# A change to a kernel

A Trainium2 kernel in Tile. Each change is traced through the code before it is run; then its result is given, and at the end why.

## The inputs

From the reference program:

~~~python
D_MODEL = 1024
BATCH = 1
SEQ = 256
DEPTH = 2
GRID_W = 64
CTX_LEN = 256
BLOCK = 128
WINDOW = 128
ROPE_THETA = 10000.0
EPS = 1e-6
NEG = -1e30
A_HEADS = 8
A_KV = 2
A_HD = 128
B_HEADS = 8
B_KV = 2
B_HD = 128
C_HEADS = 4
C_DK = 256
C_DV = 512
D_FF = 4 * D_MODEL
N_MOD = 6
A_Q = A_HEADS * A_HD
A_KVW = A_KV * A_HD
B_Q = B_HEADS * B_HD
B_KVW = B_KV * B_HD
C_QK = C_HEADS * C_DK
C_V = C_HEADS * C_DV
IN_SIZES = (A_Q, A_KVW, A_KVW, B_Q, B_KVW, B_KVW, C_QK, C_QK, C_V, C_V, D_MODEL, D_MODEL, D_MODEL)
IN_WIDTH = sum(IN_SIZES)
kernel_name = "hybrid_parallel_gqa_window_retention_dit"
_drawn_inputs = setup_inputs
def setup_inputs(seed: int = 0) -> dict:
    key = jax.random.key(seed)
    ks = jax.random.split(key, 24)
    f32 = jnp.float32
    nrm = lambda k, shape, fan: jax.random.normal(k, shape, f32) * (fan ** -0.5)
    gain = lambda k, shape: 1.0 + 0.05 * jax.random.normal(k, shape, f32)
    gamma0 = 1.0 - 2.0 ** (-5.0 - jnp.arange(C_HEADS, dtype=f32))
    base_logit = jnp.log(gamma0) - jnp.log1p(-gamma0)
    return {
        "x": jax.random.normal(ks[0], (BATCH, SEQ, D_MODEL), f32),
        "c": jax.random.normal(ks[1], (BATCH, D_MODEL), f32),
        "ctx": jax.random.normal(ks[2], (BATCH, CTX_LEN, D_MODEL), f32),
        "c_ctx": jax.random.normal(ks[3], (D_MODEL,), f32),
        "w_ada": 0.5 * nrm(ks[4], (DEPTH, D_MODEL, N_MOD * D_MODEL), D_MODEL),
        "b_ada": 0.02 * jax.random.normal(ks[5], (DEPTH, N_MOD * D_MODEL), f32),
        "norm1_g": gain(ks[6], (DEPTH, D_MODEL)),
        "norm2_g": gain(ks[7], (DEPTH, D_MODEL)),
        "w_in": nrm(ks[8], (DEPTH, D_MODEL, IN_WIDTH), D_MODEL),
        "qn_g": gain(ks[9], (DEPTH, A_HD)),
        "kn_g": gain(ks[10], (DEPTH, A_HD)),
        "sink": jax.random.normal(ks[11], (DEPTH, B_HEADS), f32),
        "ret_logit": base_logit + 0.1 * jax.random.normal(ks[12], (DEPTH, 2, C_HEADS), f32),
        "ret_norm_g": gain(ks[13], (DEPTH, C_V)),
        "w_pa": nrm(ks[14], (DEPTH, A_Q, D_MODEL), A_Q),
        "w_pb": nrm(ks[15], (DEPTH, B_Q, D_MODEL), B_Q),
        "w_pc": nrm(ks[16], (DEPTH, C_V, D_MODEL), C_V),
        "w_o": nrm(ks[17], (DEPTH, D_MODEL, D_MODEL), D_MODEL),
        "w_ff1": nrm(ks[18], (DEPTH, D_MODEL, D_FF), D_MODEL),
        "w_ff2": nrm(ks[19], (DEPTH, D_FF, D_MODEL), D_FF),
        "final_g": gain(ks[20], (D_MODEL,)),
    }
def setup_inputs(seed=0):
    import zlib
    import numpy as np
    out = dict(_drawn_inputs(seed))
    spreads = {}
    factors = {'norm1_g': 3.631,
     'qn_g': 8.0,
     'kn_g': 8.0,
     'sink': 64.0,
     'ret_norm_g': 7.444,
     'norm2_g': 3.882}
    for name, (base, spread) in spreads.items():
        noise = np.random.default_rng([zlib.crc32(name.encode()), seed]).standard_normal(out[name].shape)
        drawn = base * np.exp(spread * noise) if base else spread * noise
        out[name] = __import__('jax').numpy.asarray(drawn.astype(out[name].dtype))
    for name, factor in factors.items():
        out[name] = (out[name] * factor).astype(out[name].dtype)
    return out
~~~

## The kernel

This version passes the check below. Parts that the changes do not touch are left out, as marked.

~~~python
import numpy as np
import concourse.bass as bass
import concourse.tile as tile
from concourse import mybir
F32 = mybir.dt.float32
F32R = mybir.dt.float32r
I32 = mybir.dt.int32
AF = mybir.ActivationFunctionType
ALU = mybir.AluOpType
AX = mybir.AxisListType
P = 128
D = 1024
KT = D // P
LAT = 256
CTX = 256
TOK = LAT + CTX
DEPTH = 2
GRID_W = 64
# ... lines 19 to 21 left out
C_HEADS = 4
# ... lines 23 to 25 left out
C_Q, C_K, C_V, C_G = 3072, 4096, 5120, 7168
G_A, G_B, G_C = 9216, 10240, 11264
N_UNITS = DEPTH * 200 + 16 + 32 + 48 + 6
RAW_BUFS = 6
# ... lines 30 to 44 left out
S_N = S_LOGIT + DEPTH * 8
# ... lines 46 to 50 left out
T_N = T_D + 384
class Pair:
    def __init__(self, h, l):
        self.h, self.l = h, l
    def cols(self, a, b):
        return Pair(self.h[:, a:b], self.l[:, a:b])
# ... lines 57 to 63 stand in the diff
        self.units, self.run, self.split, self.need = units, run, split, need
class Builder:
    def __init__(self, tc, stream, xT, cvec, small, tabs, out, pools):
# ... lines 67 to 73 stand in the diff
        self.now = 0
        self.limit = 2
    def s2(self, dt=F32, shape=(128, 512), name="s2"):
        return self.pool.tile(list(shape), dt, tag="s2", name=name)
    def p4(self, shape=(128, 2, 512), name="p4"):
        return self.pool.tile(list(shape), F32R, tag="p4", name=name)
    def st(self, n, name="st"):
        return self.stp.tile([128, 8], F32, tag="st", name=name)[:, 0:n]
    def bank(self, tag, name=None):
        return self.ps.tile([128, 512], F32, tag=tag, name=name or tag)
    def pair(self, n, wide=False):
        if n == TOK or wide:
            t = self.p4(name="pair")
        else:
            t = self.s2(F32R, (128, 2, 256), name="pairs")
        return Pair(t[:, 0, 0:n], t[:, 1, 0:n])
# ... lines 90 to 100 stand in the diff
        V.tensor_scalar(out=ms, in0=src, scalar1=mult, scalar2=EPS, op0=ALU.mult, op1=ALU.add)
        V.tensor_scalar(out=y.bitcast(I32), in0=ms.bitcast(I32), scalar1=-0.5, scalar2=float(0x5F3759DF), op0=ALU.mult, op1=ALU.add)
        q = 0.375
        V.tensor_tensor(out=a, in0=y, in1=y, op=ALU.mult)
        V.tensor_tensor(out=a, in0=a, in1=ms, op=ALU.mult)
        V.scalar_tensor_tensor(out=a, in0=a, scalar=-10.0 / 3, in1=a, op0=ALU.add, op1=ALU.mult)
        V.scalar_tensor_tensor(out=y, in0=a, scalar=5.0, in1=y, op0=ALU.add, op1=ALU.mult)
        V.tensor_tensor(out=a, in0=y, in1=y, op=ALU.mult)
        V.scalar_tensor_tensor(out=a, in0=a, scalar=-0.5 * q ** 3, in1=ms, op0=ALU.mult, op1=ALU.mult)
        V.scalar_tensor_tensor(out=y, in0=a, scalar=1.5 * q, in1=y, op0=ALU.add, op1=ALU.mult)
        return y
    def col_stats(self, sqs, n, bank="S"):
        ps = self.bank(bank, "stat")
# ... lines 114 to 118 left out
    def spread(self, r, n, bank="S"):
# ... lines 120 to 126 left out
    def load_to(self, n):
        n = min(n, len(self.units))
        while self.loaded < n:
            u = self.units[self.loaded]
            u.raw = self.pool.tile([128, 1024], F32, tag="raw", name="raw")
            self.nc.sync.dma_start(out=u.raw[:, 0:u.n], in_=self.stream[self.loaded][:, 0:u.n])
            self.loaded += 1
    def split_to(self, n):
        n = min(n, len(self.units))
        while self.done < n:
            u = self.units[self.done]
            self.load_to(self.done + 1)
            if u.split:
                H, L = self.p4((128, 1024), "wh"), self.p4((128, 1024), "wl")
# ... lines 141 to 144 left out
    def push(self, fn, delay=None, cond=None):
        self.side.append((self.now + (self.delay if delay is None else delay), cond, fn))
    def side_step(self, force=False):
        for i, (t, cond, fn) in enumerate(self.side):
# ... lines 149 to 153 left out
class Layers(Builder):
    def setup(self):
        nc, V, S, T = self.nc, self.V, self.S, self.T
        c = self.const
        self.small = c.tile([128, S_N], F32, name="small")
        self.tabs = c.tile([128, T_N], F32, name="tabs")
        nc.sync.dma_start(out=self.small[:, 0:S_RN], in_=self.small_d[:, 0:S_RN])
        self.X = []
# ... lines 162 to 175 left out
        S.activation(out=th, in_=cc, func=AF.Tanh, scale=0.5)
        V.scalar_tensor_tensor(out=th, in0=th, scalar=1.0, in1=cc, op0=ALU.add, op1=ALU.mult)
        V.tensor_scalar(out=self.sT[:, :, 0:2], in0=th.rearrange("p (k r) -> p k r", r=2), scalar1=0.5, scalar2=None, op0=ALU.mult)
# ... lines 179 to 182 left out
        ps = self.bank("S", "warm")
# ... lines 184 to 188 left out
    def setup_late(self):
        V, S, c = self.V, self.S, self.const
        self.mask = c.tile([128, 384], F32, name="mask")
        m2 = self.s2()[:, 0:384]
        V.tensor_scalar(out=m2, in0=self.dist, scalar1=128.0, scalar2=NEG, op0=ALU.is_gt, op1=ALU.mult)
        V.tensor_scalar(out=self.mask, in0=self.dist, scalar1=-128.0, scalar2=NEG, op0=ALU.is_lt, op1=ALU.mult)
        V.tensor_tensor(out=self.mask, in0=self.mask, in1=m2, op=ALU.add)
        self.gnh = c.tile([128, DEPTH * 16], F32, name="gnh")
        V.tensor_scalar(out=self.gnh, in0=self.small[:, S_RN:S_RN + DEPTH * 16], scalar1=0.5, scalar2=None, op0=ALU.mult)
        self.nsink = c.tile([128, DEPTH * 8], F32, name="nsink")
        V.tensor_scalar(out=self.nsink, in0=self.small[:, S_SINK:S_SINK + DEPTH * 8], scalar1=-1.0, scalar2=None, op0=ALU.mult)
# ... lines 200 to 205 left out
        V.scalar_tensor_tensor(out=t[0], in0=x, scalar=-1.0, in1=x, op0=ALU.mult, op1=ALU.min)
        S.activation(out=t[0], in_=t[0], func=AF.Exp)
        V.tensor_scalar(out=t[1], in0=t[0], scalar1=2.0, scalar2=None, op0=ALU.add)
        V.reciprocal(out=t[1], in_=t[1])
        V.tensor_tensor(out=t[1], in0=t[1], in1=t[0], op=ALU.mult)
        V.tensor_tensor(out=t[2], in0=t[1], in1=t[1], op=ALU.mult)
        V.tensor_scalar(out=t[3], in0=t[2], scalar1=1.0 / 19, scalar2=None, op0=ALU.mult)
        for d in (17, 15, 13, 11, 9, 7, 5, 3):
            V.scalar_tensor_tensor(out=t[3], in0=t[3], scalar=1.0 / d, in1=t[2], op0=ALU.add, op1=ALU.mult)
        V.scalar_tensor_tensor(out=t[3], in0=t[3], scalar=1.0, in1=t[1], op0=ALU.add, op1=ALU.mult)
        V.tensor_scalar(out=t[0], in0=x, scalar1=0.0, scalar2=None, op0=ALU.min)
        V.scalar_tensor_tensor(out=self.lg, in0=t[3], scalar=-2.0, in1=t[0], op0=ALU.mult, op1=ALU.add)
        V.tensor_scalar(out=self.nlg, in0=self.lg, scalar1=-1.0, scalar2=None, op0=ALU.mult)
        V.tensor_scalar(out=self.lg256, in0=self.lg, scalar1=256.0, scalar2=None, op0=ALU.mult)
    def load_x(self):
# ... lines 221 to 226 stand in the diff
        T = self.T
        ps = self.bank("S", "adaf")
        for j, u in enumerate(units):
            for i in range(4):
                T.matmul(ps[32 * i:32 * i + 32, 0:256], lhsT=self.sT[:, 4 * j + i, :], rhs=u.raw[:, i * 256:(i + 1) * 256],
                         start=(j == 0), stop=(j == 1), tile_position=(0, 32 * i))
        cp = self.s2(name="adac")
        self.S.activation(out=cp[:, 0:256], in_=ps[:, 0:256], func=AF.Copy)
        return ps, cp
    def ada_fine_end(self, l, k, ps, cp):
        T, V = self.T, self.V
        for c in range(2):
            T.matmul(ps[:, 256 + 2 * c:258 + 2 * c], lhsT=cp[:, c * 128:(c + 1) * 128], rhs=self.sel, start=True, stop=True)
        for md in range(2):
            V.tensor_scalar(out=self.mods[l][:, md, k, :], in0=ps[:, 256 + 2 * md:258 + 2 * md], scalar1=self.bada(l, md)[:, k:k + 1],
                            scalar2=None, op0=ALU.add)
        self.ada_gain(l, 0, k)
    def ada_gain(self, l, which, k, n=2):
        o = (S_N1, S_N2)[which] + l * 8 + k
        self.V.tensor_scalar(out=self.G[l][:, which, k, 0:n], in0=self.mods[l][:, 1 + 3 * which, k, 0:n], scalar1=1.0,
# ... lines 247 to 260 stand in the diff
        def step(f, u):
            def run():
                if f == 0:
                    hold["acc"] = self.const.tile([128, 2, 2, 8], F32, tag="adaacc", name="adaacc", bufs=2)
                for r in rs:
                    for j in range(2):
                        junk = u.raw[:, j * 512:(j + 1) * 512] if r == rs[-1] else self.s2(name="junk")
                        self.V.scalar_tensor_tensor(out=junk, in0=u.raw[:, j * 512:(j + 1) * 512], scalar=0.5, in1=self.sb[r, j],
                                                    op0=ALU.mult, op1=ALU.mult, accum_out=hold["acc"][:, r, j, f:f + 1])
                self.prefetch()
                if f == 7:
                    end()
            return run
        def end():
            V, acc = self.V, hold["acc"]
            for r in rs:
                m = self.mods[l][:, md, :, r]
                V.tensor_tensor(out=m, in0=acc[:, r, 0], in1=acc[:, r, 1], op=ALU.add)
                V.tensor_tensor(out=m, in0=m, in1=self.bada(l, md), op=ALU.add)
# ... lines 280 to 282 left out
            if md == 2:
                V.tensor_scalar(out=self.g1h[l][:, :, 0:len(rs)], in0=self.mods[l][:, 2, :, 0:len(rs)], scalar1=0.5, scalar2=None,
                                op0=ALU.mult)
# ... lines 286 to 296 stand in the diff
        n = b - a
        sq = self.s2(name="sq")[:, 0:n]
        self.S.activation(out=sq, in_=self.X[k][:, a:b], func=AF.Square)
        acc = self.acc.setdefault(a, [])
        if acc and not apart:
            self.V.tensor_tensor(out=acc[0], in0=acc[0], in1=sq, op=ALU.add)
        else:
            acc.append(sq)
# ... lines 305 to 307 left out
    def norm_spread(self, a, b):
        if a not in self.nr:
            self.norm_stat(a, b)
        if a not in self.nR:
            self.nR[a] = self.spread(self.nr[a], b - a)
# ... lines 313 to 319 stand in the diff
            e = min(b, LAT)
            S.activation(out=t[:, a:e], in_=t[:, a:e], func=AF.Identity, scale=G[:, 0:1], bias=sh[:, 0:1])
        if b > LAT:
            e = max(a, LAT)
            V.tensor_scalar(out=t[:, e:b], in0=t[:, e:b], scalar1=G[:, 1:2], scalar2=sh[:, 1:2], op0=ALU.mult, op1=ALU.add)
# ... lines 325 to 330 stand in the diff
            ps = self.bank(tag)
            for i in range(len(ks)):
                self.f_mm(ps, u, i, xs(i), 0, n, len(ks))
            self.prefetch()
            evac(ps[:, 0:n])
        it = Item([u], run, need=need)
        it.f = (u, len(ks), n, evac, xs)
        return it
    def f_mm(self, ps, u, i, x, a, b, nk):
        w = u.pair.cols(i * 128, (i + 1) * 128)
        self.mm3(ps[:, a:b], w, x.cols(a, b), i == 0, i == nk - 1)
    def group_item(self, its, prepare, parts, mid=None):
        mat, l = its[0].units[0].desc[1:3]
        cols = tuple(it.units[0].desc[4] for it in its)
        units = [Unit("K", mat, l, (k,), cols) for k in range(KT)]
        tags = ["pj", "pj", "pj", "T", "T", "O"]
        def run():
# ... lines 348 to 351 left out
            def prep(k, a, b):
                for c, d in parts:
                    if a <= c and d <= b and not (c == 0 and k < self.made):
                        prepare(k, c, d)
# ... lines 356 to 375 left out
        it = Item(units, run)
        it.order = units
        return it
    def late_item(self, l, its, evac):
        units = [u for it in its for u in it.units]
        tags = ["pj", "pj", "pj", "T", "T", "O", "pj", "pj"]
        def run():
            pss = []
            for i, it in enumerate(its):
                pss.append(self.bank(tags[i]))
                for k in range(KT):
                    self.f_mm(pss[i], it.f[0], k, self.hg[k], 0, LAT + 2, KT)
                if i == 1:
                    self.norm_stat(0, LAT)
                if i == 4:
                    R = self.s2(name="Rs")[:, 0:LAT]
                    self.S.activation(out=R, in_=self.norm_spread(0, LAT)[:, 0:LAT], func=AF.Copy)
                    self.prefetch()
                if i >= 4:
                    for n in [i] if i > 4 else range(i + 1):
                        evac(n, pss[n], R)
            for k in range(KT):
                self.push(lambda k=k: self.make_h(l, 1, k, 0, LAT, LAT), 0)
            self.prefetch()
        return Item(units, run)
    def make_hg(self, l, k):
        S, V = self.S, self.V
        t = self.p4(name="hg")
        H, L = t[:, 0, 0:LAT + 2], t[:, 1, 0:LAT + 2]
        x, G, sh = self.X[k][:, 0:LAT], self.G[l][:, 1, k, 0:1], self.mods[l][:, 3, k, 0:1].to_broadcast([128, 2])
        S.activation(out=H[:, 0:LAT], in_=x, func=AF.Copy, scale=G)
        V.scalar_tensor_tensor(out=L[:, 0:LAT], in0=x, scalar=G, in1=H[:, 0:LAT].bitcast(F32), op0=ALU.mult, op1=ALU.subtract)
        self.split(Pair(H[:, LAT:LAT + 2], L[:, LAT:LAT + 2]), sh)
        self.hg[k] = Pair(H, L)
    def start_item(self, its, fine, slices):
        order = [u for f, w in zip(fine, slices) for u in f + [w]]
        tags = ["pj", "pj", "pj", "T", "T", "O"]
        def run():
            begin()
            self.setup_late()
# ... lines 416 to 422 stand in the diff
            self.load_to(RAW_BUFS)
            self.acc_begin()
            for k in range(KT):
                self.acc_add(k, 0, TOK, k >= 6)
            self.norm_stat(0, TOK)
            ada = {0: self.ada_fine(0, 0, fine[0])}
            self.warm(3)
            self.norm_spread(0, TOK)
            self.ada_fine_end(0, 0, *ada[0])
# ... lines 432 to 447 left out
        it = Item([], run)
        it.order = order
        return it
    def split_item(self, its, parts, evac, hooks):
        units = [u for it in its for u in it.units]
        tags = ["pj", "pj", "pj", "T", "T", "O"]
        def run():
            pss = [self.bank(tags[i]) for i in range(len(its))]
            for a, b in parts:
                if a == parts[-1][0]:
                    self.split_to(self.at + NEXT_AHEAD)
                for i, (it, ps) in enumerate(zip(its, pss)):
                    u, nk, n, _, xs = it.f
                    for k in range(nk):
                        self.f_mm(ps, u, k, xs(k), a, b, nk)
                    evac(it, ps, a, b)
                    if a == parts[-1][0] and i in hooks:
                        hooks[i]()
            self.prefetch()
        return Item(units, run, need=its[0].need)
    def v_items(self, l, col, dst):
        us = [Unit("V", "w_in", l, range(4 * j, 4 * j + 4), col) for j in range(2)]
        hold = {}
        def step(j):
            def run():
                if j == 0:
                    hold["b"] = [self.bank("pj") for _ in range(2)]
                u = us[j]
                for tt in range(4):
                    o = hold["b"][tt // 2][:, (tt % 2) * 256:(tt % 2) * 256 + 256]
                    for i in range(4):
                        h = self.h[4 * j + i].cols(tt * 128, (tt + 1) * 128)
                        self.mm3(o, h, u.pair.cols(i * 256, (i + 1) * 256), j == 0 and i == 0 and tt % 2 == 0, j == 1 and i == 3 and tt % 2 == 1)
                self.prefetch()
                if j == 1:
                    for b in range(2):
# ... lines 484 to 489 stand in the diff
        a, b = x1[:, 0:LAT], x2[:, 0:LAT]
        V.tensor_tensor(out=t[:, 0:256], in0=a, in1=self.cosC, op=ALU.mult)
        V.tensor_tensor(out=t[:, 256:512], in0=b, in1=self.sinC, op=ALU.mult)
        V.tensor_tensor(out=u[:, 0:256], in0=a, in1=self.sinC, op=ALU.mult)
        V.tensor_tensor(out=u[:, 256:512], in0=b, in1=self.cosC, op=ALU.mult)
        V.tensor_tensor(out=a, in0=t[:, 0:256], in1=t[:, 256:512], op=ALU.subtract)
        V.tensor_tensor(out=b, in0=u[:, 0:256], in1=u[:, 256:512], op=ALU.add)
    def c_head(self, l, h, nq):
        S, V, T = self.S, self.V, self.T
        st = {"k": [None] * 2, "q": [None] * 2, "g": [None] * 4, "v": 0}
        o = {"c": h, "st": st}
        def kq_evac(key, half, n, last):
            def evac(ps):
                x = self.s2(name="cx")[:, 0:n]
                S.activation(out=x, in_=ps, func=AF.Copy)
                st[key][half] = x
                if half == 1:
                    self.rope_c(*st[key])
                    for i in range(2):
                        p = self.pair(n)
# ... lines 510 to 517 stand in the diff
                t = self.s2(name="sg")[:, 0:nq]
                S.activation(out=t, in_=ps, func=AF.Tanh, scale=0.5)
                V.scalar_tensor_tensor(out=t, in0=t, scalar=1.0, in1=ps, op0=ALU.add, op1=ALU.mult)
# ... lines 521 to 534 stand in the diff
            js = [(0, 1), (2,), (3,)][i] if full else [(0, 1), (2, 3)][i]
            n = nq if len(js) == 1 else LAT
            ps = self.bank("S", "at")
            for x, j in enumerate(js):
                for d in range(2):
                    self.mm3(ps[:, x * n:(x + 1) * n], st["k"][d].cols(j * 128, (j + 1) * 128), st["q"][d].cols(0, n), d == 0, d == 1)
            t = self.s2(name="att")
# ... lines 542 to 547 left out
            p4 = self.p4(name="at")
            p = Pair(p4[:, 0], p4[:, 1])
            self.split(p, t)
            for x, j in enumerate(js):
                st["at"][j] = p.cols(x * n, (x + 1) * n)
            if i + 1 < (3 if full else 2):
# ... lines 554 to 560 stand in the diff
            for x in range(2):
                tt = 2 * b + x
                ps = self.bank("S", "pv")
                js = (0, 1, 2, 3) if b == 0 else (2, 3)
                for j in js:
                    H, L = st["vt"][j // 2]
                    self.mm3(ps, st["at"][j].cols(tt * 128, (tt + 1) * 128), Pair(H[:, j % 2], L[:, j % 2]), j == js[0], j == js[-1])
                ot = self.s2(name="o")
                S.activation(out=ot, in_=ps, func=AF.Square, accum_out=ss[:, x:x + 1])
                st["o"][tt] = ot
                pss.append(ps)
            r = self.rsqrt(ss, 2, 1.0 / 512)
            for x in range(2):
                V.tensor_scalar(out=st["o"][2 * b + x], in0=pss[x], scalar1=r[:, x:x + 1], scalar2=None, op0=ALU.mult)
# ... lines 575 to 581 stand in the diff
                T.transpose(ps[:, tt * 128:(tt + 1) * 128], st["o"][tt][:, e * 128:(e + 1) * 128], self.ident)
            t = self.s2(name="yc")[:, 0:nq]
            c = l * 16 + h * 4 + e
            V.scalar_tensor_tensor(out=t, in0=ps[:, 0:nq], scalar=self.gnh[:, c:c + 1], in1=st["g"][e], op0=ALU.mult, op1=ALU.mult)
            p = self.pair(nq)
            self.split(p, t)
            self.yc[h * 4 + e] = p
            if e < 3:
                self.push(lambda: t_step(e + 1))
        hx = lambda i: self.h[i]
        K = range(KT)
# ... lines 593 to 602 stand in the diff
        lgf, lgb = self.lg[:, f:f + 1], self.lg[:, b:b + 1]
        LL = self.const.tile([128, 384], F32, tag="LL", name="LL")
        LC = self.const.tile([128, 384], F32, tag="LC", name="LC")
        t = self.s2(name="dec")[:, 0:384]
        V.tensor_scalar(out=LL, in0=self.dist, scalar1=0.0, scalar2=lgf, op0=ALU.max, op1=ALU.mult)
        S.activation(out=LL, in_=LL, func=AF.Exp)
        V.tensor_scalar(out=t, in0=self.dist, scalar1=0.0, scalar2=self.nlg[:, b:b + 1], op0=ALU.min, op1=ALU.mult)
        S.activation(out=t, in_=t, func=AF.Exp)
        V.tensor_tensor(out=LL, in0=LL, in1=t, op=ALU.min)
        V.tensor_tensor(out=LL[:, 128:256], in0=LL[:, 128:256], in1=self.ident, op=ALU.add)
        S.activation(out=LC, in_=self.dist, func=AF.Exp, scale=lgf, bias=self.lg256[:, f:f + 1])
        t2 = self.s2(name="dec2")[:, 0:384]
        S.activation(out=t2, in_=self.dist, func=AF.Exp, scale=self.nlg[:, b:b + 1], bias=self.lg256[:, b:b + 1])
        V.tensor_tensor(out=LC, in0=LC, in1=t2, op=ALU.add)
        st["LL"], st["LC"] = LL, LC
    def rope_ab(self, x):
        V = self.V
# ... lines 620 to 622 left out
        V.tensor_tensor(out=r[0:64, 256:512], in0=a[64:128], in1=self.sinA[64:128], op=ALU.mult)
        V.tensor_tensor(out=r[64:128, 256:512], in0=a[0:64], in1=self.sinA[0:64], op=ALU.mult)
        V.tensor_tensor(out=a, in0=r[:, 0:256], in1=r[:, 256:512], op=ALU.add)
    def ab_kv(self, l, br):
        S, V = self.S, self.V
        kv = {"k": [None, None], "v": [None, None]}
        def k_evac(g):
            def evac(ps):
                x = self.s2(name="kx")
                if br == "A":
                    S.activation(out=x, in_=ps, func=AF.Copy, scale=self.small[:, S_KN + l:S_KN + l + 1])
                    sq = self.s2(name="ksq")
                    S.activation(out=sq, in_=ps, func=AF.Square)
                    self.rope_ab(x)
                    self.push(lambda: k_norm(g, x, sq))
                else:
                    S.activation(out=x, in_=ps, func=AF.Copy)
                    self.rope_ab(x)
                    k_done(g, x)
# ... lines 642 to 653 left out
        def v_dst(b):
            t = self.p4((128, 2, 2, 256), "vab")
            kv["v"][b] = Pair(t[:, 0], t[:, 1])
            return kv["v"][b]
# ... lines 658 to 662 left out
    def ab_head(self, l, br, h, nq, kv):
        S, V, T = self.S, self.V, self.T
        g = h // 4
        st = {"p": {}}
# ... lines 667 to 741 left out
        def t_step(i):
            if nq == TOK:
                if i == 0:
                    turn((2,), TOK)
                    turn((3,), TOK)
                    self.push(lambda: t_step(1))
                else:
                    turn((0, 1), LAT)
                    self.push(pv_step)
            else:
                turn((0, 1), LAT)
                turn((2, 3), LAT)
                self.push(pv_step)
        def pv_step():
            ps = self.bank("O", "pv")
            for j in (2, 3, 0, 1):
                p = st["pt"][j]
                n = nq if j >= 2 else LAT
                vv = kv["v"][j // 2]
                c = slice(g * 128, (g + 1) * 128)
                v = Pair(vv.h[:, j % 2, c], vv.l[:, j % 2, c])
                self.mm3(ps[:, 0:n], v, p, j == 2, j == 1)
            p = self.pair(nq)
            self.split(p, ps[:, 0:nq])
            self.yab[br][h] = p
        return self.f_item("w_in", l, range(KT), (A_Q if br == "A" else B_Q) + h * 128, lambda i: self.h[i], nq, q_evac)
    def layer(self, l):
        S, V, T = self.S, self.V, self.T
        full = l < DEPTH - 1
        nq = TOK if full else LAT
        add = self.items.extend
        K = range(KT)
# ... lines 774 to 779 stand in the diff
            self.pc01_done = False
            self.y = [None] * KT
            self.gate = {}
            self.delay = 1 if full else 2
        def gate_item(name, col, m):
            def evac(ps):
                t = self.s2(name="gate")[:, 0:nq]
                S.activation(out=t, in_=ps, func=AF.Tanh, scale=0.5)
                self.gate[name, m] = t
            return self.f_item("w_in", l, K, col + m * 128, hx, nq, evac)
        def y_tile(m):
# ... lines 791 to 797 stand in the diff
                if half == 0:
                    S.activation(out=y_tile(m), in_=ps, func=AF.Copy)
                    if m == 7:
                        self.pc01_done = True
                else:
                    V.tensor_tensor(out=self.y[m], in0=ps, in1=self.y[m], op=ALU.add)
                    V.scalar_tensor_tensor(out=self.y[m], in0=self.gate["c", m], scalar=1.0, in1=self.y[m], op0=ALU.add, op1=ALU.mult)
            e0 = half * 8
            return self.f_item("w_pc", l, range(e0, e0 + 8), m * 128, lambda i: self.yc[e0 + i], nq, evac,
                               need=lambda: all(self.yc[e0:e0 + 8]))
        def pab_item(br, m):
            def evac(ps):
                t = self.s2(name="pab")[:, 0:nq]
                V.scalar_tensor_tensor(out=t, in0=self.gate[br, m], scalar=1.0, in1=ps, op0=ALU.add, op1=ALU.mult)
                V.tensor_tensor(out=self.y[m], in0=self.y[m], in1=t, op=ALU.add)
                if br == "B":
                    p = self.pair(nq)
                    self.split(p, self.y[m])
                    self.y[m] = p
# ... lines 817 to 832 left out
        def wo_item(m):
            def evac(ps):
                for a, b in parts:
                    wo_part(m, ps, a, b)
# ... lines 837 to 839 left out
        C = [self.c_head(l, h, nq) for h in range(C_HEADS)]
        kvA, kvB = self.ab_kv(l, "A"), self.ab_kv(l, "B")
        qA = [self.ab_head(l, "A", h, nq, kvA) for h in range(8)]
        qB = [self.ab_head(l, "B", h, nq, kvB) for h in range(8)]
        ga, gb, gc = ([gate_item(n, c, m) for m in range(8)] for n, c in (("A", G_A), ("B", G_B), ("c", G_C)))
        pa, pb = ([pab_item(n, m) for m in range(8)] for n in "AB")
        pc = [[pc_item(i, m) for m in range(8)] for i in range(2)]
        wo = [wo_item(m) for m in range(8)]
        def prep1(k, a, b):
# ... lines 849 to 858 stand in the diff
            g1 = self.start_item(seq1, fine, [Unit("K", "w_in", 0, (k,), cols) for k in range(KT)])
        else:
            g1 = self.group_item(seq1, prep1, [(0, LAT), (LAT, TOK)])
        run0 = g1.run
        def run1():
            start()
# ... lines 865 to 877 stand in the diff
        seq += [qA[0], qA[1], ga[0], qA[2], qA[3], ga[1], qA[4], qA[5], ga[2], qA[6], qA[7]] + ga[3:]
        if full:
# ... lines 880 to 891 stand in the diff
                self.made = 1
                self.make_h(*which, 0, 0, LAT, TOK)
            return {1: lambda: self.norm_stat(0, LAT), 2: spread}
        if full:
            wo[4:] = [self.split_item(wo[4:], parts, lambda it, ps, a, b: wo_part(it.m, ps, a, b), hooks((l, 1)))]
        seq += pb + wo
        if l == 0:
            ada = [it for md in (2, 4, 3, 5) for it in self.ada_items(0, md)]
# ... lines 900 to 906 stand in the diff
        add(seq)
        hid = {}
        def ff1_out(i, src, bias=0.0):
            t = self.s2(name="rl")[:, 0:nq]
            S.activation(out=t, in_=src, func=AF.Relu, bias=bias)
            S.activation(out=t, in_=t, func=AF.Square)
            hid[i] = self.pair(nq, True)
            self.split(hid[i], t)
# ... lines 915 to 919 left out
        def ff1_item(c, i):
            def evac(ps):
                ff1_out(i, ps)
            return self.f_item("w_ff1", l, K, (c * 8 + i) * 128, hx, nq, evac)
        def ff2_item(c, m):
            def evac(ps):
                if c < 3:
                    resid(m, ps, self.mods[l][:, 5], 0, nq)
                else:
                    for a, b in parts:
                        ff2_part(m, ps, a, b)
            it = self.f_item("w_ff2", l, range(c * 8, c * 8 + 8), m * 128, lambda i: hid[i], nq, evac)
            it.m = m
# ... lines 933 to 938 stand in the diff
        def prep2(k, a, b):
            if k == 0:
# ... lines 941 to 944 left out
        first = self.group_item(f1[0][:6], prep2, parts, self.ada_factors) if full else self.late_item(l, f1[0], ff1_late)
        seq = [first] + (f1[0][6:] if full else []) + f2[0]
# ... lines 947 to 950 left out
        if full:
            ada = [it for md in (1, 0, 2, 4, 3, 5) for it in self.ada_items(l + 1, md)]
# ... lines 953 to 958 left out
            seq = out
        add(seq)
    def finish(self):
        R = self.norm_spread(0, LAT)
        t = [self.pool.tile([128, 4, LAT], F32, tag="p4", name="out") for _ in range(2)]
        for i, (a, b) in enumerate(PIECES):
            o = t[a // 4][:, a % 4:a % 4 + b - a]
            for k in range(a, b):
                self.V.scalar_tensor_tensor(out=o[:, k - a], in0=self.X[k][:, 0:LAT], scalar=self.small[:, S_FG + k:S_FG + k + 1],
                                            in1=R[:, 0:LAT], op0=ALU.mult, op1=ALU.mult)
# ... lines 969 to 976 stand in the diff
        for it in self.items:
            for u in getattr(it, "order", it.units):
                u.split = it.split and u.desc[0] != "AF"
                self.units.append(u)
            it.end = len(self.units)
        self.loaded = self.done = 0
        for it in self.items:
# ... lines 984 to 989 left out
            for _ in range(self.limit):
                if not self.side_step():
                    break
# ... lines 993 to 995 left out
        self.finish()
        assert self.done == len(self.units) == N_UNITS, (self.done, len(self.units))
        return [u.desc for u in self.units]
# ... lines 999 to 1008 stand in the diff
    BUFS = {"s2": 27, "p4": 32, "raw": RAW_BUFS}
    def __init__(self, pool):
        self.pool = pool
    def tile(self, shape, dt, tag, name, bufs=None):
        return self.pool.tile(shape, dt, tag=tag, name=name, bufs=self.BUFS[tag])
class _Psum(_Main):
    BUFS = {"pj": 3, "S": 2, "T": 2, "O": 1}
def _tables():
    t = np.zeros((128, T_N), np.float32)
    pos = np.arange(LAT)
    row, col = (pos // GRID_W).astype(np.float32), (pos % GRID_W).astype(np.float32)
# ... lines 1020 to 1035 left out
def _pack(desc, ins):
    kind, mat, l, ks, col = desc
    w = ins[mat][l]
    if kind == "AT":
        return w[:, col:col + 128].T
    if kind == "K":
        r = w[ks[0] * 128:(ks[0] + 1) * 128]
        return np.concatenate([r[:, c:c + 128] for c in col] + [np.zeros((128, 256), np.float32)], axis=1)
# ... lines 1044 to 1049 stand in the diff
def kernel(**ins):
    import concourse.bacc as bacc
    from concourse.bass_utils import run_bass_kernel_spmd
    ins = {k: np.asarray(v) for k, v in ins.items()}
    nc = bacc.Bacc("TRN2", target_bir_lowering=False, num_devices=1, dynamic_dma_scratch_size=1024)
    def dram(name, shape, kind="ExternalInput"):
        return nc.dram_tensor(name, shape, F32, kind=kind).ap()
    xT = np.concatenate([ins["x"][0], ins["ctx"][0]], axis=0).T.reshape(KT, P, TOK)
    tile_cols = lambda a, n: a.reshape(n, 128).T
    bc = lambda a: np.broadcast_to(a.reshape(1, -1), (128, a.size))
    cc = np.stack([tile_cols(ins["c"][0], 8), tile_cols(ins["c_ctx"], 8)], axis=2).reshape(128, 16)
    small = np.concatenate([
# ... lines 1062 to 1064 left out
    cvec = np.broadcast_to(np.stack([ins["c"][0], ins["c_ctx"]])[None], (128, 2, D))
# ... lines 1066 to 1072 left out
~~~

## The check

Each version is built for the chip and then run in the instruction-level simulator with its race detector on. The run must end, and the outputs must be finite and agree with the reference within bounds. A version can fail by a data race, a semaphore race, a deadlock, NaN or inf, wrong values, a read of memory that it has not written, or a refusal by the build. The simulator fills memory that was never written with NaN and refuses most reads of bytes that still belong to an earlier tile. Tile gives a tile its slot at its first write; tiles of one tag take their slots in the order in which the code first writes them, while other ready work may be reordered; a deadlock over slots is found when the kernel is built.

## Change 1, to the kernel above

~~~diff
--- before.py
+++ after.py
@@ -57,7 +57,7 @@
 class Unit:
     def __init__(self, kind, mat, layer, ks, col):
         self.desc = (kind, mat, layer, tuple(ks), col)
-        self.raw = self.pair = None
+        self.raw = self.pair = self.fast = None
         self.n = 768 if kind == "K" else 1024
 class Item:
     def __init__(self, units, run, split=True, need=None):
@@ -67,7 +67,7 @@
         self.tc, self.nc = tc, tc.nc
         self.T, self.S, self.V = tc.nc.tensor, tc.nc.scalar, tc.nc.vector
         self.stream, self.xT, self.cvec, self.small_d, self.tabs_d, self.out = stream, xT, cvec, small, tabs, out
-        self.pool, self.stp, self.ps, self.const = pools
+        self.pool, self.stp, self.ps, self.const, self.dram = pools
         self.units = []
         self.items = []
         self.side = []
@@ -90,11 +90,11 @@
     def split(self, pair, src):
         self.S.activation(out=pair.h, in_=src, func=AF.Copy)
         self.V.tensor_tensor(out=pair.l, in0=src, in1=pair.h.bitcast(F32), op=ALU.subtract)
-    def mm3(self, out, w, x, first, last):
+    def mm3(self, out, w, x, first, last, more=False):
         mm = self.T.matmul
-        mm(out, lhsT=w.h, rhs=x.h, start=first, stop=False)
-        mm(out, lhsT=w.h, rhs=x.l, start=False, stop=False)
-        mm(out, lhsT=w.l, rhs=x.h, start=False, stop=last)
+        mm(out, lhsT=w.h, rhs=x.h, start=first, stop=False, skip_group_check=more)
+        mm(out, lhsT=w.h, rhs=x.l, start=False, stop=False, skip_group_check=more)
+        mm(out, lhsT=w.l, rhs=x.h, start=False, stop=last, skip_group_check=more)
     def rsqrt(self, src, n, mult):
         V = self.V
         ms, y, a = self.st(n), self.st(n), self.st(n)
@@ -221,6 +221,13 @@
         self.X = [self.s2(name=f"x{k}") for k in range(KT)]
         for k in range(KT):
             self.nc.sync.dma_start(out=self.X[k], in_=self.xT[k])
+    def keep_x(self, k):
+        self.kept[k] = self.dram.tile([128, LAT], F32, name=f"kept{k}")
+        self.nc.scalar.dma_start(out=self.kept[k], in_=self.X[k][:, 0:LAT])
+    def fetch_x(self):
+        for k in range(KT):
+            self.X[k] = self.ytile[k]
+            self.nc.sync.dma_start(out=self.X[k][:, 0:LAT], in_=self.kept[k])
     def bada(self, l, md):
         return self.small[:, S_BADA + l * 48 + md * 8:S_BADA + l * 48 + md * 8 + 8]
     def ada_fine(self, l, k, units):
@@ -247,14 +254,17 @@
                              scalar2=self.small[:, o:o + 1], op0=ALU.add, op1=ALU.mult)
     def ada_factors(self, delay):
         self.sb = {}
+        def load(r, j):
+            self.sb[r, j] = self.s2(name="cb")
+            self.nc.scalar.dma_start(out=self.sb[r, j], in_=self.cvec[:, r, j * 512:(j + 1) * 512])
         def make(r, j):
-            c, t = self.s2(name="cb"), self.s2(name="ct")
-            self.nc.scalar.dma_start(out=c, in_=self.cvec[:, r, j * 512:(j + 1) * 512])
+            c, t = self.sb[r, j], self.s2(name="ct")
             self.S.activation(out=t, in_=c, func=AF.Tanh, scale=0.5)
             self.V.scalar_tensor_tensor(out=c, in0=t, scalar=1.0, in1=c, op0=ALU.add, op1=ALU.mult)
-            self.sb[r, j] = c
         for i in range(4):
-            self.push(lambda r=i // 2, j=i % 2: make(r, j), delay + i)
+            self.push(lambda r=i // 2, j=i % 2: load(r, j), delay)
+        for i in range(4):
+            self.push(lambda r=i // 2, j=i % 2: make(r, j), delay + 1 + i)
     def ada_items(self, l, md):
         hold = {}
         rs = range(2) if l == 0 or md < 2 else range(1)
@@ -286,11 +296,17 @@
             self.ada_done.add((l, md))
         return [Item([u], step(f, u), split=False) for f in range(8) for u in [Unit("AT", "w_ada", l, range(8), md * 1024 + f * 128)]]
     def prefetch(self):
-        n, i = 0, self.at
+        n, i, fast = 0, self.at, None
         while i < len(self.units) and n < AHEAD:
+            fast = self.units[i].fast
+            if fast:
+                break
             n += self.units[i].split
             i += 1
         self.split_to(i)
+        if fast:
+            self.load_to(self.done + RAW_BUFS)
+            fast(0)
     def acc_begin(self):
         self.acc, self.nr, self.nR = {}, {}, {}
     def acc_add(self, k, a, b, apart=False):
@@ -313,7 +329,9 @@
         return self.nR[a]
     def make_h(self, l, which, k, a, b, n):
         V, S, R = self.V, self.S, self.nR[a]
-        t = self.s2(name="ht")
+        if a == 0:
+            self.ht[k] = self.s2(name="ht")
+        t = self.ht[k]
         V.tensor_tensor(out=t[:, a:b], in0=self.X[k][:, a:b], in1=R[:, 0:b - a], op=ALU.mult)
         G, sh = self.G[l][:, which, k], self.mods[l][:, 3 * which, k]
         if a < LAT:
@@ -325,6 +343,21 @@
         if a == 0:
             self.h[k] = self.pair(n, True)
         self.split(self.h[k].cols(a, b), t[:, a:b])
+        if which == 0 and b == TOK and k >= KT // 2 and self.fast:
+            self.h_sums(k - KT // 2)
+    def h_sums(self, k):
+        add = self.nc.gpsimd.tensor_tensor
+        a, b = self.ht[k], self.ht[k + KT // 2]
+        f, g = self.s2(name="hs"), self.s2(name="hs")
+        add(out=f[:, 0:LAT], in0=a[:, LAT:TOK], in1=b[:, LAT:TOK], op=ALU.add)
+        add(out=g[:, 0:LAT], in0=a[:, 0:LAT], in1=a[:, LAT:TOK], op=ALU.subtract)
+        add(out=f[:, LAT:TOK], in0=f[:, 0:LAT], in1=a[:, 0:LAT], op=ALU.subtract)
+        add(out=g[:, LAT:TOK], in0=b[:, 0:LAT], in1=f[:, LAT:TOK], op=ALU.subtract)
+        def finish():
+            self.hs[k] = [self.pair(TOK), self.pair(TOK)]
+            for p, t in zip(self.hs[k], (f, g)):
+                self.split(p, t)
+        self.push(finish, 0)
     def f_item(self, mat, l, ks, col, xs, n, evac, need=None, tag="pj"):
         u = Unit("F", mat, l, ks, col)
         def run():
@@ -416,7 +449,7 @@
             self.prefetch()
             for it, ps in zip(its, pss):
                 it.f[3](ps)
-            self.ada_factors(2)
+            self.ada_factors(18)
         pss = []
         def begin():
             pss.extend(self.bank(t) for t in tags)
@@ -484,6 +517,68 @@
                         self.split(dst(b), hold["b"][b].rearrange("p (t c) -> p t c", t=2))
             return run
         return [Item([us[j]], step(j)) for j in range(2)]
+    def fast_items(self, mat, l, col, take):
+        us = {(x, y): [Unit("W", mat, l, (4 * x + 2 * n, 4 * x + 2 * n + 1), col + 512 * y) for n in range(2)]
+              for x, y in ((0, 0), (0, 1), (1, 1), (1, 0))}
+        units = [u for q in us.values() for u in q]
+        gp, V, S = self.nc.gpsimd, self.V, self.S
+        made, hold = {}, {}
+        def sub(eng, out, a, b):
+            for n in range(2):
+                eng.tensor_tensor(out=us[out][n].raw, in0=us[a][n].raw, in1=us[b][n].raw, op=ALU.subtract)
+        def prep(p):
+            if p in made or p > 6:
+                return
+            made[p] = []
+            for u in us[((0, 0), (0, 0), (0, 0), (0, 1), (1, 1), (1, 0), (1, 0))[p]]:
+                w = Pair(self.p4((128, 1024), "wh"), self.p4((128, 1024), "wl"))
+                self.split(w, u.raw)
+                made[p].append(w)
+            if p == 0:
+                sub(gp, (0, 0), (0, 1), (0, 0))
+                sub(gp, (0, 1), (1, 1), (0, 1))
+            elif p == 1:
+                sub(V, (0, 0), (1, 1), (0, 0))
+            elif p == 5:
+                sub(V, (1, 0), (1, 0), (0, 0))
+        def left(p, k, i):
+            o = i * 128
+            if p in (0, 5):
+                return self.h[k + 4 * (p == 5)].cols(o, o + 128)
+            if p == 6:
+                return self.h[k + 4].cols(LAT + o, LAT + o + 128)
+            o += (p % 2 == 0) * LAT
+            return self.hs[k][p // 3].cols(o, o + 128)
+        def evac(p, i):
+            a, c = (hold[n][i] for n in "ac")
+            if p in (0, 2, 3):
+                t = hold[p, i] = self.s2(name="part")
+                S.activation(out=t, in_=a, func=AF.Copy)
+            if p >= 3:
+                o = take(i, *((1, 1), (1, 0), (0, 0), (0, 1))[p - 3])
+            if p == 6:
+                S.activation(out=o, in_=a, func=AF.Copy)
+            elif p >= 3:
+                V.tensor_tensor(out=o, in0=c, in1=hold[(3, 2, 0)[p - 3], i], op=ALU.add)
+        def step(p):
+            def run():
+                prep(p)
+                if p == 0:
+                    for n, tags in (("a", ("pj", "pj")), ("c", ("pj", "T"))):
+                        hold[n] = [self.bank(t) for t in tags]
+                for i in range(2):
+                    out = hold["acaacca"[p]][i]
+                    for k in range(4):
+                        w = made[p][k // 2].cols(k % 2 * 512, k % 2 * 512 + 512)
+                        self.mm3(out, left(p, k, i), w, p in (0, 1, 5) and k == 0, k == 3, p not in (0, 1, 5))
+                    evac(p, i)
+                    if i == 0:
+                        prep(p + 1)
+                if p == 6:
+                    self.prefetch()
+            return run
+        units[0].fast = prep
+        return [Item(units if p == 0 else [], step(p), split=False) for p in range(7)]
     def rope_c(self, x1, x2):
         V = self.V
         t, u = self.s2(name="rc"), self.s2(name="rc2")
@@ -510,8 +605,7 @@
                         self.split(p, st[key][i])
                         st[key][i] = p
                     if last:
-                        self.c_decay(l, h, st)
-                        self.push(lambda: at_step(0))
+                        self.push(begin, cond=lambda: self.at_done == h and (C_HEADS - 1, 3) in self.v)
             return evac
         def g_evac(e):
             def evac(ps):
@@ -521,14 +615,14 @@
                 st["g"][e] = t
             return evac
         st["vt"] = [None, None]
-        def v_dst(c):
-            def dst(b):
-                if c == 0:
-                    st["vt"][b] = (self.p4((128, 2, 512), "vh"), self.p4((128, 2, 512), "vl"))
-                st["v"] += 1
-                H, L = st["vt"][b]
-                return Pair(H[:, :, c * 256:(c + 1) * 256], L[:, :, c * 256:(c + 1) * 256])
-            return dst
+        def v_split(b):
+            st["vt"][b] = H, L = self.p4((128, 2, 512), "vh"), self.p4((128, 2, 512), "vl")
+            for x in range(2):
+                self.split(Pair(H[:, x], L[:, x]), self.v[h, 2 * b + x])
+            st["v"] += 1
+        def begin():
+            self.c_decay(l, h, st)
+            at_step(0)
         st["at"] = {}
         def at_step(i):
             full = nq == TOK
@@ -554,7 +648,10 @@
                 self.push(lambda: at_step(i + 1))
             else:
                 st["o"] = {}
-                self.push(lambda: pv_step(0), cond=lambda: st["v"] == 4)
+                self.at_done = h + 1
+                for b in range(2):
+                    self.push(lambda b=b: v_split(b))
+                self.push(lambda: pv_step(0), cond=lambda: st["v"] == 2)
         def pv_step(b):
             ss = self.st(2)
             pss = []
@@ -575,7 +672,7 @@
             if b == 0 and nq == TOK:
                 self.push(lambda: pv_step(1))
             else:
-                self.push(lambda: t_step(0), cond=self.y_gate(h))
+                self.push(lambda: t_step(0), cond=self.y_gate(h, st))
         def t_step(e):
             ps = self.bank("T", "ot")
             for tt in range(nq // 128):
@@ -593,10 +690,9 @@
         o["kq"] = [self.f_item("w_in", l, K, C_K + h * 256 + i * 128, hx, TOK, kq_evac("k", i, TOK, False)) for i in range(2)]
         o["kq"] += [self.f_item("w_in", l, K, C_Q + h * 256 + i * 128, hx, nq, kq_evac("q", i, nq, i == 1)) for i in range(2)]
         o["g"] = [self.f_item("w_in", l, K, C_G + h * 512 + e * 128, hx, nq, g_evac(e)) for e in range(4)]
-        o["v"] = [it for c in range(2) for it in self.v_items(l, C_V + h * 512 + c * 256, v_dst(c))]
         return o
-    def y_gate(self, h):
-        return None if h < 2 else (lambda: self.pc01_done)
+    def y_gate(self, h, st):
+        return lambda: None not in st["g"] and (h < 2 or self.pc01_done)
     def c_decay(self, l, h, st):
         S, V = self.S, self.V
         f, b = (l * 2 + 0) * 4 + h, (l * 2 + 1) * 4 + h
@@ -774,6 +870,8 @@
         hx = lambda i: self.h[i]
         def start():
             self.hg = [None] * KT
+            self.v = {}
+            self.at_done = 0
             self.l = l
             self.yc = [None] * 16
             self.yab = {"A": [None] * 8, "B": [None] * 8}
@@ -791,7 +889,8 @@
             if full:
                 self.y[m] = self.s2(name="y")
             else:
-                self.y[m] = self.X[m][:, LAT:TOK]
+                self.ytile[m] = self.s2(name="y")
+                self.y[m] = self.ytile[m][:, LAT:TOK]
             return self.y[m]
         def pc_item(half, m):
             def evac(ps):
@@ -849,10 +948,7 @@
             if k == 0:
                 self.norm_spread(a, b)
             self.make_h(l, 0, k, a, b, TOK)
-        if full:
-            seq1 = C[0]["kq"] + C[0]["g"][:2]
-        else:
-            seq1 = C[0]["kq"][:2] + kvA["kit"] + kvB["kit"]
+        seq1 = C[0]["kq"] + C[1]["kq"][:2] if full else C[0]["kq"][:2] + kvA["kit"] + kvB["kit"]
         if l == 0:
             fine = [[Unit("AF", "w_ada", 0, range(4 * j, 4 * j + 4), k * 128) for j in range(2)] for k in range(KT)]
             cols = tuple(it.units[0].desc[4] for it in seq1)
@@ -865,13 +961,15 @@
             run0()
         g1.run = run1
         add([g1])
-        seq = []
-        for h in range(C_HEADS):
-            s = C[h]["kq"] + C[h]["g"] + C[h]["v"]
-            if h == 2:
-                s = C[h]["kq"] + C[h]["g"] + pc[0] + C[h]["v"]
-            seq += [it for it in s if it not in seq1]
-        seq += [it for it in kvA["kit"] + kvA["vit"] + kvB["kit"] + kvB["vit"] if it not in seq1]
+        def v_tile(c):
+            def take(i, j, t):
+                v = self.v[2 * c + j, 2 * t + i] = self.s2(name="v")
+                return v
+            return take
+        fast = [it for c in range(2) for it in self.fast_items("w_in", l, C_V + 1024 * c, v_tile(c))]
+        seq = C[0]["kq"] + (C[1]["kq"] if full else []) + fast + C[1]["kq"][0 if not full else 4:] + C[0]["g"] + C[2]["kq"] + C[1]["g"] + pc[0] + C[3]["kq"] + C[2]["g"]
+        seq += kvA["kit"] + kvA["vit"] + C[3]["g"] + kvB["kit"] + kvB["vit"]
+        seq = [it for it in seq if it not in seq1]
         for m in range(8):
             seq += [gc[m], pc[1][m]]
         turns = lambda *x: [i for t in zip(*x) for i in t]
@@ -880,12 +978,11 @@
             seq += pa[:4] + turns(qB[:4], pa[4:]) + [qB[4], qB[5], gb[0], qB[6], qB[7]] + gb[1:]
         else:
             seq += turns(qB, pa) + gb
-        if full:
-            r = pb[0].run
-            def with_x():
-                self.load_x()
-                r()
-            pb[0].run = with_x
+        r = pb[0].run
+        def with_x():
+            (self.load_x if full else self.fetch_x)()
+            r()
+        pb[0].run = with_x
         def hooks(which):
             def spread():
                 self.norm_spread(0, LAT)
@@ -900,7 +997,7 @@
             out = []
             for i, it in enumerate(seq):
                 out.append(it)
-                if i >= 16 and i % 2 == 0 and ada:
+                if i >= 22 and i % 2 == 0 and ada:
                     out.append(ada.pop(0))
             assert not ada
             seq = out
@@ -933,6 +1030,8 @@
             return it
         def ff2_part(m, ps, a, b):
             resid(m, ps, self.mods[l][:, 5], a, b)
+            if full and a == 0:
+                self.keep_x(m)
             if m == 0 and a == 0:
                 self.acc_begin()
             self.acc_add(m, a, b, m == 7 and not full)
@@ -969,8 +1068,10 @@
             (self.nc.sync, self.nc.scalar)[i % 2].dma_start(out=self.out[:, a:b], in_=o)
     def go(self):
         self.ada_done = set()
-        self.h = [None] * KT
+        self.h, self.ht, self.hs = [None] * KT, [None] * KT, [None] * (KT // 2)
         self.made = 0
+        self.fast = True
+        self.kept, self.ytile = [None] * KT, [None] * KT
         self.setup()
         for l in range(DEPTH):
             self.layer(l)
@@ -999,10 +1100,10 @@
 def build(nc, stream, xT, cvec, small, tabs, out):
     with tile.TileContext(nc) as tc:
         with tc.tile_pool(name="const", bufs=1) as const, tc.tile_pool(name="main", bufs=1) as pool, \
-                tc.tile_pool(name="st", bufs=24) as stp, \
+                tc.tile_pool(name="st", bufs=24) as stp, tc.tile_pool(name="dram", bufs=1, space=bass.MemoryType.DRAM) as dram, \
                 tc.tile_pool(name="ps", bufs=1, space=bass.MemoryType.PSUM) as ps, \
                 tc.manual_schedule(engines={mybir.EngineType.SP}):
-            b = Layers(tc, stream, xT, cvec, small, tabs, out, (_Main(pool), stp, _Psum(ps), const))
+            b = Layers(tc, stream, xT, cvec, small, tabs, out, (_Main(pool), stp, _Psum(ps), const, dram))
             order = b.go()
     return order
 class _Main:
@@ -1044,6 +1145,8 @@
     rows = [w[k * 128:(k + 1) * 128] for k in ks]
     if kind == "F":
         return np.concatenate([r[:, col:col + 128] for r in rows], axis=1)
+    if kind == "W":
+        return np.concatenate([r[:, col:col + 512] for r in rows], axis=1)
     if kind == "V":
         return np.concatenate([r[:, col:col + 256] for r in rows], axis=1)
     return np.concatenate([r[:, c:c + 128] for r in rows for c in (col, 1024 + col)], axis=1)
~~~

### Trace

1. Diff in order.
 - `Unit.fast`, a DRAM pool, and `mm3(..., more)` passing `skip_group_check`.
 - `keep_x`/`fetch_x`: X goes to DRAM tiles and back into `ytile`.
 - `ada_factors` is split into loads and makes; its delay goes from 2 to 18.
 - `prefetch` stops at a fast unit.
 - `make_h` keeps `self.ht[k]`; `h_sums` (GpSimd, s2, p4).
 - `fast_items`: raw, p4, banks pj/T.
 - `begin`, `v_split`, `at_done`, `y_gate`.
 - Layer 1 y moves to its own s2 tiles; item order; ada threshold 22; `_pack` kind "W".

2. Unit count. Removed: 4 heads x 2 columns x 2 "V" units = 16 per layer. Added: 2 calls x 4 blocks x 2 = 16 "W" units. `N_UNITS` still agrees. Items p=1..6 have `units` empty, so their `end` equals that of p=0.

3. Is the seven-product algebra right? A11, A12 are latent tokens (h 0-3, h 4-7); A21, A22 are context tokens. `h_sums` gives f = [A21+A22 = S1, S1-A11 = S2] and g = [A11-A21 = S3, A12-S2 = S4]. In `prep`:
 - p0 splits B11, then makes (0,0)=B12-B11=T1 and (0,1)=B22-B12=T3.
 - p1 splits T1, then makes (0,0)=B22-T1=T2.
 - p2 splits T2, p3 T3, p4 B22.
 - p5 splits B21, then makes (1,0)=B21-T2; p6 splits that.

 `left`: p0 A11; p1 `hs[k][0]` at 0 = S1; p2 at 256 = S2; p3 `hs[k][1]` at 0 = S3; p4 at 256 = S4; p5 A12; p6 A22. All match their weights.

4. Accumulators, from `"acaacca"[p]`. Bank a: A11·B11 (kept as part 0), +S2·T2 (part 2), +S3·T3 (part 3), then +A22·(B21-T2) at p6. Bank c: S1·T1, +S4·B22, then a fresh start at p5 with A12·B21.
 - p3 takes (1,1): c + part 3 = C22.
 - p4 takes (1,0): c + part 2 = C12.
 - p5 takes (0,0): c + part 0 = C11.
 - p6 takes (0,1): a = C21.

 `take(i, j, t)` stores `v[2c+j, 2t+i]`, so j is the head and t the token half. Values are right, and `_pack` lays each W unit as two k rows x 512 columns, matching `cols(k % 2 * 512, ...)`.

5. Does reopening a stopped group lose sums? Each output fills one bank; `start` is set only for p in (0,1,5) at k==0. The Trainium skill's PSUM page says that `last_mm` has no observable effect and a matmul without `first_mm` adds where bits are set. ScalarE and VectorE reads do not alter bits, so p2, p3, p4, p6 accumulate. `more` is true exactly there.

6. Banks: a takes two pj, c one pj and one T; pj has 3, T has 2. No other pj is asked for between p0 and p6. Side work on T has the second slot, and the held T is released by p5's evacuation, which waits on nothing behind it. Closed.

7. Raw slots: six. `prefetch` does `load_to(self.done + RAW_BUFS)`, so (0,0), (0,1), (1,1) fill all six. The pair (1,0) must wait, yet p5 needs (1,0) and (0,0) together. Is that a cycle? (0,1) has its last read at prep(3), and (1,1) at prep(4). Slots come from a free pool, so (1,0) can take those of (0,1) while (0,0) lives on. prep(1) to prep(3) need nothing from the pending DMAs. After prep(6) all are read; the next group's six loads follow. Closed given free-pool slots.

8. GpSimd operands: raw, ht, hs are all SBUF F32, with none in PSUM. The Trainium skill warns that consecutive Pool instructions may read stale bytes across cores; here each elementwise add stays on its own partitions, and Tile adds waits.

9. p4 slots, layer 0 in the fast phase: h 8, hs 8, C0 kq 4, C1 kq 4 = 24. Each product holds 4 weight tiles, and `prep(p + 1)` adds 4: 32, exactly the limit. The third set of four waits on matmuls already ahead of it, so the count fits. Layer 1: h 8, hs 8, C0 k 2, A and B k 4, weights 8 = 30, q pairs being in s2.

10. Is `hs[k]` set before p1 reads it? `h_sums` pushes four `finish` calls with delay 0 in the first item; with two per item they precede item 4 (g1, two kq, p0, p1). In layer 1 they are ahead of any later push too.

11. `ht` for part (LAT, TOK): `if a == 0` sets it first, including `make_h(*which, 0, 0, LAT, TOK)` in the hook. `h_sums` fires only at which==0 and b==TOK with k>=4, when ht[k-4] is complete if k runs ascending; the group loop's middle is left out.

12. s2, 27 slots. Last group: v 16 at p6, with the part tiles dropping as v grows (p3: v 10 + parts 6). `begin` for head 0 is ready from item 13, when (3,3) appears at p3. Then about now=17 a first `v_split` frees 2; at 18-19 four cb; items 17-20 sg 4: counting only that split, 14+4+4 = 22, plus ct. By 21 the second split frees two more before C2's cx and rc. In pc[0]: v 8, cb 4, y 8, and the waiting o 4 replace v tiles of head 2. Roughly 24 at the peak; tight, with side-step selection left out.

13. Does `self.sb` exist at the first ada item? Loads at 18-19, makes at t=19 to 22, done about now=22. The first ada follows seq[22], item 24. Closed, by two items.

14. `at_done`: reset in `start`, raised after head h's last at step; `begin` of h+1 rewrites `LL` and `LC` only then. `v_split` for h reads `v[h, *]`: heads 0, 1 are complete after the first group, well before. `pv_step` needs st["v"]==2, and `y_gate` needs all sg.

15. Layer 1 X: `keep_x(m)` follows the latent resid for every m of the last ff2 pass in layer 0; DRAM names are distinct per k, as for const tiles. `fetch_x` at `pb[0]` writes columns 0:256 of `ytile`, made by pc half 0; y uses 256:512. Tile orders the DRAM write and read through the tile. Nothing prints a read of X between the norm and that fetch.

16. No step leaves a certain fault. The riskiest access is the p5 subtraction needing (1,0) and (0,0) in raw together, closed by (0,1)'s last read at prep(3). What remains is slot tightness in s2 and p4, where a deadlock would be the likeliest failure. The forecast is a pass.

Verdict before the run: it passes the check (chance of passing: 73 in 100).

### Result

The version deadlocked.

~~~text
DeadlockException: Deadlock detected!
Tile LL_2095 (needed by I-2098, InstTensorScalarPtr from kernel.py::703) is waiting for a slot of tag 'LL' (without tag= or offset=, a tile's tag is its name) of pool 'const' (bufs=1); all of that tag's slots are held by LL_1428.
Tile LC_2096 (needed by I-2104, InstActivation from kernel.py::709) is waiting for a slot of tag 'LC' (without tag= or offset=, a tile's tag is its name) of pool 'const' (bufs=1); all of that tag's slots are held by LC_1429.
Tile raw_1826 (needed by I-1827, InstDMACopy from kernel.py::132) is waiting for a slot of tag 'raw' (without tag= or offset=, a tile's tag is its name) of pool 'main' (bufs=6); all of that tag's slots are held by raw_1498, raw_1639, raw_1677, raw_1715, raw_1751, raw_1757.
Tile rc2_1831 (needed by I-1834, InstTensorTensor from kernel.py::588) is waiting for a slot of tag 's2' of pool 'main' (bufs=27); all of that tag's slots are held by cb_1644, cb_1646, cb_1682, cb_1684, cx_1759, cx_1828, o_1566, o_1581, o_1772, o_1781, rc_1830, sg_1549, sg_1641, sg_1679, sg_1717, v_1014, v_1028, v_1052, v_1270, v_1294, v_1340, v_1364, v_1391, v_1413, v_1472, v_1486, v_990.
Tile ot_2127 (needed by I-2128, InstMatmult from kernel.py::679) is waiting for a slot of tag 'T' of pool 'ps' (bufs=2); all of that tag's slots are held by ot_1895, ot_2016.
If the tiles on a line above must be live at the same time, raise bufs= for their tag or give some of them another tag.
  line 1170, in kernel: order = build(nc, dram("stream", (N_UNITS, 128, 1024)), dram("x_t", xT.shape), dram("cvec", cvec.shape), dram("small", small.shape),
  line 1101, in build: with tile.TileContext(nc) as tc:
~~~

## Why change 1 failed

Another version passed the same check. Against the failing version:

~~~diff
--- before.py
+++ after.py
@@ -449,7 +449,7 @@
             self.prefetch()
             for it, ps in zip(its, pss):
                 it.f[3](ps)
-            self.ada_factors(18)
+            self.ada_factors(26)
         pss = []
         def begin():
             pss.extend(self.bank(t) for t in tags)
@@ -997,7 +997,7 @@
             out = []
             for i, it in enumerate(seq):
                 out.append(it)
-                if i >= 22 and i % 2 == 0 and ada:
+                if i >= 30 and i % 2 == 0 and ada:
                     out.append(ada.pop(0))
             assert not ada
             seq = out
~~~

The rule comes from the message and the stated checker facts: a deadlock over slots stops the build, and tiles of one tag are first written in code order. The message lists the 27 holders of `s2`: 12 `v`, 4 `cb`, 4 `sg`, 4 `o`, 2 `cx`, 1 `rc`. `rc2_1831`, the second temporary of `rope_c` (`t, u = self.s2(name="rc"), self.s2(name="rc2")`), would be the 28th.

The 12 `v` tiles are heads 1 to 3, with head 0's four already split. The `o` and `sg` tiles are head 0's. `t_step` frees them, but each `sg` only when its step writes an `s2` tile `yc`, which comes after `rc2` in code order, and the `o` tiles only after the last step's transposes, which need a `T` slot that is freed once an earlier step's `yc` is written. The `cx` pair (likely head 2's key) waits for the rope itself. The `cb` tiles live until the late ada items. Nothing held can be released before `rc2`. The waits on `raw`, `T`, `LL` and `LC` are likely consequences.

`self.ada_factors(18)` loads all four `cb` tiles among head 0's gate items, just before head 2's `kq`. The repair's `self.ada_factors(26)` moves them past all four `kq` items (items 21 to 24), so the same sum without the four `cb` is 24 at that rope. The threshold 30 delays the ada items so that the factors still exist first. This cures the cycle; on that sum the margin is three slots. Side steps no longer spent on the `cb` loads and makes can also run head 0's and head 1's steps earlier, so the real count there may differ.

On a chip. The build stops while the instructions are being ordered, so no program exists and nothing reaches a chip.

The trace in hindsight. Step 12 went wrong. It reached "14+4+4 = 22", then said "the second split frees two more before C2's cx and rc" and never added that rope up. After the split: 12 `v`, 4 `sg` and 4 `cb` make 20; the four `o`, two `cx`, `rc` and `rc2` make 28 against 27. The step charged `o` only at the later `pc[0]` point, with `v` already at 8, and called 24 the peak. It assumed that head 0's turns and head 1's splits would have run by then.

The printed item order shows the overlap: `C[0]["g"] + C[2]["kq"]` right after the fast items, with delay 18 inside it and each `t_step` itself asking for a `yc`. Step 16 did name slot tightness in `s2` as the likeliest failure, so the area was right and the sum missing. The message does not bear out its choice of (1,0) in `raw` as the riskiest access. Step 13's ordering of `cb` before the ada items is not contradicted by the message.

To carry over. When a change delays or adds tiles in a shared tag, total the live tiles at every item that takes several temporaries, including tiles whose release itself needs a later slot of that tag. Compare each total with `bufs`, not just the one at the presumed peak.
